# A change to a kernel

A Trainium2 kernel in raw Bass for eight cores. Each change is traced through the code before it is run; then its result is given, and at the end why.

## The inputs

From the reference program:

~~~python
D_MODEL = 1024
BATCH = 8
SEQ = 2048
DEPTH = 1
DEC_BATCH = 128
DEC_SEQ = 1
PAST_LEN = 8192
D_MIX = D_MODEL
D_REC = D_MIX // 2
N_REC_BLOCKS = 8
REC_BLOCK = D_REC // N_REC_BLOCKS
CONV_W = 4
LRU_C = 8.0
N_HEADS = 8
HEAD_DIM = 64
N_KV_HEADS = 2
GQA_GROUP = N_HEADS // N_KV_HEADS
D_ATTN = N_HEADS * HEAD_DIM
D_KV = N_KV_HEADS * HEAD_DIM
WINDOW = 128
ATTN_BLOCK = 128
D_FF = -(-8 * D_MODEL // (3 * 256)) * 256
D_IN = 2 * D_REC + D_ATTN + 2 * D_KV
IN_SPLITS = (D_REC, 2 * D_REC, 2 * D_REC + D_ATTN, 2 * D_REC + D_ATTN + D_KV)
EPS = 1e-6
def setup_inputs(seed: int = 0) -> dict:
    key = jax.random.key(seed)
    ks = jax.random.split(key, 24)
    f32 = jnp.float32
    w_buf = min(WINDOW, PAST_LEN)
    def nrm(k, shape, scale):
        return jax.random.normal(k, shape, f32) * scale
    def gain(k, shape):
        return 1.0 + 0.05 * jax.random.normal(k, shape, f32)
    a0 = jax.random.uniform(ks[14], (DEPTH, D_REC), f32, 0.9, 0.999)
    s = a0 ** (1.0 / LRU_C)
    lru_lambda = jnp.log(s) - jnp.log1p(-s)
    return {
        'x_prompt': nrm(ks[0], (BATCH, SEQ, D_MODEL), 1.0),
        'x_sample': nrm(ks[1], (DEC_BATCH, DEC_SEQ, D_MODEL), 1.0),
        'cache_k_win': nrm(ks[2], (DEPTH, DEC_BATCH, w_buf, N_KV_HEADS, HEAD_DIM), 1.0),
        'cache_v_win': nrm(ks[3], (DEPTH, DEC_BATCH, w_buf, N_KV_HEADS, HEAD_DIM), 1.0),
        'state_conv': nrm(ks[4], (DEPTH, DEC_BATCH, CONV_W - 1, D_REC), 1.0),
        'state_h': nrm(ks[5], (DEPTH, DEC_BATCH, D_REC), 0.5),
        'norm1_g': gain(ks[6], (DEPTH, D_MODEL)),
        'w_in': nrm(ks[7], (DEPTH, D_MODEL, D_IN), D_MODEL ** -0.5),
        'conv_w': nrm(ks[8], (DEPTH, CONV_W, D_REC), CONV_W ** -0.5),
        'conv_b': nrm(ks[9], (DEPTH, D_REC), 0.02),
        'gate_a_w': nrm(ks[10], (DEPTH, N_REC_BLOCKS, REC_BLOCK, REC_BLOCK), REC_BLOCK ** -0.5),
        'gate_a_b': nrm(ks[11], (DEPTH, D_REC), 0.02),
        'gate_x_w': nrm(ks[12], (DEPTH, N_REC_BLOCKS, REC_BLOCK, REC_BLOCK), REC_BLOCK ** -0.5),
        'gate_x_b': nrm(ks[13], (DEPTH, D_REC), 0.02),
        'lru_lambda': lru_lambda,
        'attn_sinks': nrm(ks[15], (DEPTH, N_HEADS), 0.5),
        'rec_norm_g': gain(ks[16], (DEPTH, D_REC)),
        'attn_norm_g': gain(ks[17], (DEPTH, D_ATTN)),
        'w_out': nrm(ks[18], (DEPTH, D_MIX, D_MODEL), D_MIX ** -0.5),
        'norm2_g': gain(ks[19], (DEPTH, D_MODEL)),
        'w_gate': nrm(ks[20], (DEPTH, D_MODEL, D_FF), D_MODEL ** -0.5),
        'w_up': nrm(ks[21], (DEPTH, D_MODEL, D_FF), D_MODEL ** -0.5),
        'w_down': nrm(ks[22], (DEPTH, D_FF, D_MODEL), D_FF ** -0.5),
        'final_norm_g': gain(ks[23], (D_MODEL,)),
    }
~~~

## The kernel

This version passes the check below. Parts that the changes do not touch are left out, as marked.

~~~python
from contextlib import ExitStack
import numpy as np
import concourse.bass as bass
import concourse.mybir as mybir
from concourse.bass_utils import run_bass_kernel_spmd
F32 = mybir.dt.float32
BF16 = mybir.dt.bfloat16
AF = mybir.ActivationFunctionType
ALU = mybir.AluOpType
AX = mybir.AxisListType
NCORES = 8
D = 1024
SEQ = 2048
NSMP = 16
DFF = 2816
NF = 22
HF = 11
EPS = 1e-6
TT = 512
NT = 4
NEG = -30000.0
SHARED = {
    "pe_smp": ("s_front", "s_z", "s_bd", "s_qt", "s_sc", "s_st", "s_pt", "s_pv", "s_gram", "s_wo"),
# ... lines 24 to 35 stand in the diff
    def __init__(self):
        self.value, self.step, self.first = {}, {}, True
    def start(self, nc, stack):
        self.nc, self.stack = nc, stack
        self.sems, self.count = {}, {}
        self.now, self.first = (-2, 0), not self.value
    def sem(self, name):
        if name not in self.sems:
            self.sems[name] = self.stack.enter_context(self.nc.semaphore("s_" + name))
        return self.sems[name]
    def done(self, name, *key, by=1):
        s = SEM_OF.get(name, name)
        self.count[s] = self.count.get(s, 0) + by
        self.value[(name, key)] = s, self.count[s]
        self.step[(name, key)] = self.now
        return self.sem(s), by
    def landed(self, name, *key):
        return self.done(name, *key, by=16)
    def after(self, name, *key):
        assert (name, key) in self.value or self.first, (name, key)
        s, value = self.value.get((name, key), (SEM_OF.get(name, name), 1))
        assert self.step.get((name, key), self.now) <= self.now, (name, key, self.step[(name, key)], self.now)
        return self.sem(s), value
# ... lines 59 to 64 left out
    def wait_ge(self, sem, value):
        if self.seen.get(sem.name, 0) < value:
            self.seen[sem.name] = value
            self.engine.wait_ge(sem, value)
class Banks:
# ... lines 70 to 74 left out
    def take(self, key, freed, among):
        i = min(range(among), key=self.since)
        assert self.since(i) <= self.tally.now, (key, self.tally.now, self.free)
        before, self.free[i] = self.free[i], freed
        self.place[key] = i
# ... lines 80 to 88 stand in the diff
          "wout": (39, 41, 51, 60), "n2": (53, 55, 57, 62), "n1": (29, 38, 48, 56), "xres": (12, 13, 14, 15)}
STARTS = {-1: {"kv": 9, "q": 10, "rg": (8, 20), "rstat": 35, "att": (12, 15, 18, 21, 24, 27, 30, 33), "tail": (37, 38, 39, 40),
               "wout": (42, 43, 44, 45), "n2": (44, 45, 46, 47), "n1": (26, 31, 36, 41)},
          0: {"kv": 0, "q": 1, "rg": (4, 18), "rstat": 33, "att": (10, 15, 20, 26, 34, 37, 40, 46), "tail": (36, 37, 45, 54),
# ... lines 93 to 98 left out
def timetable(t):
    u, plan = t + 1, []
    def task(start, stages, name, *args):
        plan.append((start, stages, name, args))
# ... lines 103 to 117 left out
    if t == -1:
        for s in range(4):
            task(s, 5, "norm", "n1", 0, s)
        task(4, 5, "norm", "sn", 0, 0)
# ... lines 122 to 138 stand in the diff
        at = STARTS[t]
        task(at["kv"], 5, "kv", u)
        for c in range(4):
            task(at["q"] + c, 2, "q", u, c)
        for pair in range(2):
# ... lines 144 to 157 left out
    for j in range(NSLOT[t]):
        side = [(name, j - start, *args) for start, stages, name, args in plan if 0 <= j - start < stages]
        ffn = [("ffn", j, t)] if 0 <= t < NT else []
# ... lines 161 to 165 left out
def emit(nc, T, places):
    done, landed, after, latest = T.done, T.landed, T.after, T.latest
    st = ExitStack()
    T.start(nc, st)
    def din(name, shape, dt=F32):
        return nc.dram_tensor(name, list(shape), dt, kind="ExternalInput").ap()
    def dout(name, shape):
        return nc.dram_tensor(name, list(shape), F32, kind="ExternalOutput").ap()
    xp_d = din("xp", [SEQ, D]); xs_d = din("xs", [NSMP, D])
# ... lines 175 to 182 stand in the diff
    ident_d = din("ident", [128, 128])
    mask_d = din("mask", [128, 2, 256])
    yp_d = dout("y_p", [SEQ, D]); ys_d = dout("y_s", [NSMP, D])
    pk_d = dout("p_k", [128, 128]); pv_d = dout("p_v", [128, 128])
# ... lines 187 to 203 stand in the diff
    GB = sb("GB", [128, 2, D])
    COLS = sb("COLS", [128, 64]); DER = sb("DER", [128, 32]); NSINK = sb("NSINK", [128, 8])
    PW = sb("PW", [128, 2])
    RES = [sb(f"RES{i}", [128, 4, D]) for i in range(2)]
# ... lines 208 to 211 left out
    FFT = sb("FFT", [128, HF * 512], BF16)
    TH = sb("TH", [128, 2, 512])
    XR = [sb(f"XR{i}", [128, 516]) for i in range(2)]
    XC = [sb(f"XC{i}", [128, 512]) for i in range(2)]
# ... lines 216 to 228 left out
    O2 = sb("O2", [128, 512], BF16)
    SM = sb("SM", [128, 96])
    XSMP = sb("XSMP", [NSMP, D])
    XTS = [sb(f"XTS{i}", [128, 8, NSMP], BF16) for i in range(2)]
    SZ = sb("SZ", [128, 560])
    FFTS = SZ[:, 0:176].bitcast(BF16).rearrange("p (f b) -> p f b", f=NF)
# ... lines 235 to 255 left out
    FB = [psum(f"FB{i}", [128, 512]) for i in range(4)]
    MB = Banks([psum(f"MB{i}", [128, 512]) for i in range(4)] + FB, places, T)
    STG = [RES[1][:, i, :] for i in range(4)]
# ... lines 259 to 262 left out
    def norm_of(kind, u, s):
        if kind in ("sn", "n2s", "fs"):
            a = {"sn": 76, "n2s": 78, "fs": 80}[kind]
            return XSMP[:, :], NSMP, a, a + 1, {"sn": None, "n2s": 0, "fs": 1}[kind]
        a = {"n1": 0, "n2": 8, "f": 16}[kind] + s
        src = XSTG[:, :] if kind == "n1" and u else RES[u % 2][:, s, :]
# ... lines 269 to 274 stand in the diff
        for t in range(-1, NT + 1):
            for n, (name, k, *args) in enumerate(timetable(t)):
                T.now = (t, n)
                if name in steps:
                    steps[name](k, *args)
    def pe_program(e):
# ... lines 281 to 287 left out
        def norm(k, kind, u, s):
            if k == 3 and kind not in ("f", "fs"):
                R = norm_of(kind, u, s)[1]
                pe.wait_ge(*after("xn", kind, u, s))
                pe.wait_ge(*after("idb"))
                ps = bf(take(("nt", kind, u, s), "xt", kind, u, s))
                x = XN[XNSLOT[(kind, u, s)]]
                for c in range(8):
                    ins = e.transpose(ps[:, c * 128:c * 128 + R], x[0:R, c * 128:(c + 1) * 128], IDB[0:R, 0:R])
# ... lines 297 to 303 stand in the diff
            ins.then_inc(*done("win", *key))
        def kv(k, u):
            if k == 0:
                pe.wait_ge(*after("xt", "n1", u, 3))
# ... lines 308 to 314 stand in the diff
                        ins = e.matmul(ps[:, i * 128:(i + 1) * 128], XT1[:, c, i * 128:(i + 1) * 128], WIN[:, V_, c, :], start=(c == 0), stop=(c == 7))
                ins.then_inc(*done("win", "v", u))
            if k == 2 and u == NT - 1:
# ... lines 318 to 321 left out
        def q(k, u, c):
            if k == 0:
                chunk(Q_ + c, ("q", u, c), "qb", u, c)
        def rg(k, u, a):
# ... lines 326 to 334 stand in the diff
                if u == 0:
                    pe.wait_ge(*after("bdx_c"))
                ps = take(("r", u, c), "tr", u, c)
                e.matmul(ps[:, :], BDA[:, c, :], XCB[c % 2][:, :], start=True, stop=True).then_inc(*done("bda", u, c))
            if k in (5, 7):
                c = a if k == 5 else b
# ... lines 341 to 349 stand in the diff
                ps = take(("gram", u), "gram", u, 3)
                for s in range(4):
# ... lines 352 to 355 left out
        def att(k, u, m):
            i, cp = m // 2, m % 2
            if k == 0:
                pe.wait_ge(*after("qb", u, 2 * cp + 1))
                pe.wait_ge(*after("kt", u))
                if u == 0:
                    pe.wait_ge(*after("l_mask"))
                    pe.wait_ge(*after("kvinit"))
                var = 1 if u == 0 and i == 0 else 0
                banks = [take(("sc", u, m, g), "exp", u, m, 2 * g + 1) for g in range(2)]
                k0 = blk(u, i) * 128
# ... lines 367 to 388 left out
        def tail(k, u, i):
            if k == 3:
                pe.wait_ge(*after("o2", u, i))
# ... lines 392 to 395 left out
        def wout(k, u, s):
            if k == 0:
                pe.wait_ge(*after("att", u, s))
                pe.wait_ge(*after("rec", u, 3))
                if u == 0:
                    pe.wait_ge(*after("woutc", 21))
                for dh in range(2):
                    ps = take(("wo", u, s, dh), "wo", u, s, dh)
                    for c in range(8):
                        x = (REC if c < 4 else ATT)[:, c % 4, s * 128:(s + 1) * 128]
                        ins = e.matmul(ps[:, :], x, WOUT[:, c, dh * 512:(dh + 1) * 512], start=(c == 0), stop=(c == 7))
                    ins.then_inc(*done("wout", u, s, dh))
        def ffn_smp(h, pair, n):
# ... lines 409 to 428 stand in the diff
                elif t or h:
                    pe.wait_ge(*(after("add", t, 0, 1, ib) if h else after("add", t - 1, 1, 1, ib)))
# ... lines 431 to 437 stand in the diff
                    ffn_smp(h, fl // 2, 2)
                return
            d = jj - 22
            if t == RT and d == 0:
# ... lines 442 to 455 stand in the diff
                ins.then_inc(*done("piece", p))
            if t == RT:
                if pc == 0:
                    take(("sd", h, dh), "s_add", h, dh)
# ... lines 460 to 466 stand in the diff
                pe.wait_ge(*after("s_ff", h, pair))
                ps = bf(take(("sft", h, pair), "s_ffts", h, pair))
                for q2 in range(2 if pair < 5 else 1):
                    ins = e.transpose(ps[:, q2 * NSMP:(q2 + 1) * NSMP], SFF[:, q2, :], IDB[0:NSMP, 0:NSMP])
                ins.then_inc(*done("s_ft", h, pair))
        def smp(_, k):
# ... lines 473 to 481 stand in the diff
                for c in range(8):
                    ins = e.matmul(ps[0:NSMP, :].rearrange("p (h j) -> p h j", h=4), XTS[0][:, c, :], WIN[:, Q_:Q_ + 4, c, :], start=(c == 0), stop=(c == 7))
# ... lines 484 to 545 left out
            if k in (25, 26, 27, 28):
                dh, n = divmod(k - 25, 2)
# ... lines 548 to 553 left out
    def act_program(e):
        T.now = (-2, 0)
        act = Waits(e)
        def norm(k, kind, u, s):
# ... lines 558 to 581 left out
        def kv(k, u):
# ... lines 583 to 594 left out
        def rg(k, u, a):
# ... lines 596 to 648 left out
        def tail(k, u, i):
# ... lines 650 to 656 left out
        def ffn(j, t):
            h, jj = divmod(j, 34)
            if jj < 22 and jj % 2:
                fl = jj // 2
                f = HF * h + fl
                act.wait_ge(*after("gate", t, f))
                if f >= 2:
                    act.wait_ge(*after("ffm", t, f - 2))
                e.activation(TH[:, f % 2, :], FB[2 * fl % 4][:, :], AF.Tanh, scale=0.5).then_inc(*done("th", t, f))
        def sffn(k, h, pair):
            n = 2 if pair < 5 else 1
            if k == 0:
                act.wait_ge(*after("s_up", h, pair))
                if h or pair:
                    act.wait_ge(*after("s_ff", *((h, pair - 1) if pair else (0, 5))))
                g = MB.of(("su", h, pair))[0:NSMP, :].rearrange("p (q g j) -> p q g j", q=2, g=2)
                e.activation(STH[:, 0:n, :], g[:, 0:n, 0, :], AF.Tanh, scale=0.5).then_inc(*done("s_fth", h, pair))
            if k == 3:
                act.wait_ge(*after("s_ft", h, pair))
# ... lines 676 to 684 stand in the diff
                act.wait_ge(*after("l_sst"))
                ps = MB.of(("s_front",))[:, 0:128].rearrange("p (g c b) -> p g c b", g=2, c=4)
                e.copy(SXR, ps[:, 0]).then_inc(*done("s_xr"))
                e.activation(SGX, ps[:, 1], AF.Gelu_apprx_tanh).then_inc(*done("s_gx"))
            if k == 2:
                act.wait_ge(*after("s_z", 0))
                e.activation(ZQ, MB.of(("s_zq",))[0:NSMP, :], AF.Identity, scale=0.125).then_inc(*done("s_zq"))
# ... lines 692 to 737 left out
    def dve_program(e):
        T.now = (-2, 0)
        dve = Waits(e)
        def norm(k, kind, u, s):
# ... lines 742 to 744 left out
            dve.wait_ge(*after("rs", kind, u, s))
            if kind in ("f", "fs"):
                dve.wait_ge(*after("l_gb"))
                e.scalar_tensor_tensor(src, src, SM[0:R, ro:ro + 1], GB[0:R, g, :], ALU.mult, ALU.mult).then_inc(*done("y", kind, u, s))
# ... lines 749 to 754 left out
            if g is None:
                e.tensor_scalar(XN[x][0:R, :], src, SM[0:R, ro:ro + 1], None, ALU.mult).then_inc(*done("xn", kind, u, s))
            else:
# ... lines 758 to 766 stand in the diff
            e.tensor_copy(BDX[:], XT2F[:, 1]).then_inc(*done("bdx_c"))
        def kv(k, u):
            if k == 1:
                dve.wait_ge(*after("win", "k", u))
                if u == 0:
                    dve.wait_ge(*after("kvinit"))
# ... lines 773 to 780 left out
        def rg(k, u, a):
            b = a + 1
            if k in (2, 3):
                c = a if k == 2 else b
                xr, xc = XR[c % 2], XC[c % 2]
# ... lines 786 to 817 left out
        def rstat(k, u):
# ... lines 819 to 823 left out
        def att(k, u, m):
# ... lines 825 to 847 left out
            if k == 6:
# ... lines 849 to 852 left out
                e.tensor_tensor(den, ps[:, :, 64], SM[:, o + 8:o + 12], ALU.add).then_inc(*done("den0", u, m))
# ... lines 854 to 856 left out
                if u or i >= 4:
                    before = (u, i - 2) if i >= 2 else (u - 1, i + 2)
                    dve.wait_ge(*after("sq", "o", *before))
                    dve.wait_ge(*after("o2", *before))
                dst = o1_of(u, i).rearrange("p (c g d) -> p g c d", c=4, g=2)[:, :, 2 * cp:2 * cp + 2, :]
# ... lines 862 to 874 stand in the diff
                    dve.wait_ge(*after("wout", u, s, dh))
                    e.scalar_tensor_tensor(x, MB.of(("wo", u, s, dh))[:, :], SM[:, 36 + s:37 + s], x, ALU.mult, ALU.add).then_inc(*done("wo", u, s, dh))
        def ffn(j, t):
            h, jj = divmod(j, 34)
            if jj <= 22 and jj >= 2 and jj % 2 == 0:
                fl = jj // 2 - 1
                f = HF * h + fl
                dve.wait_ge(*after("th", t, f))
                dve.wait_ge(*after("up", t, f))
                e.scalar_tensor_tensor(TH[:, f % 2, :], TH[:, f % 2, :], 1.0, FB[(2 * fl + 1) % 4][:, :], ALU.add, ALU.mult).then_inc(*done("thu", t, f))
                dve.wait_ge(*after("thu", t, f))
                e.scalar_tensor_tensor(FFT[:, fl * 512:(fl + 1) * 512], FB[2 * fl % 4][:, :], 0.5, TH[:, f % 2, :], ALU.mult, ALU.mult).then_inc(*done("ffm", t, f))
        def adds(k, t, h, dh):
            for s in range(4):
                x = RES[t % 2][:, s, dh * 512:(dh + 1) * 512]
                dve.wait_ge(*after("acc", t, h, dh, s))
                if h:
                    dve.wait_ge(*after("add", t, 0, dh, s))
# ... lines 893 to 899 stand in the diff
        def sffn(k, h, pair):
            n = 2 if pair < 5 else 1
            if k == 1:
                g = MB.of(("su", h, pair))[0:NSMP, :].rearrange("p (q g j) -> p q g j", q=2, g=2)
                dve.wait_ge(*after("s_fth", h, pair))
                e.scalar_tensor_tensor(STH[:, 0:n, :], STH[:, 0:n, :], 1.0, g[:, 0:n, 1, :], ALU.add, ALU.mult).then_inc(*done("s_fy", h, pair))
                dve.wait_ge(*after("s_fy", h, pair))
                if h or pair:
                    dve.wait_ge(*after("s_ft", *((h, pair - 1) if pair else (0, 5))))
                e.scalar_tensor_tensor(SFF[:, 0:n, :], g[:, 0:n, 0, :], 0.5, STH[:, 0:n, :], ALU.mult, ALU.mult).then_inc(*done("s_ff", h, pair))
        def smp(_, k):
            cols4 = lambda ap: ap.unsqueeze(2).broadcast_to([128, 4, NSMP])
            if k == 3:
                dve.wait_ge(*after("l_sst"))
                dve.wait_ge(*after("s_xr"))
                for j in range(4):
# ... lines 916 to 918 left out
                    e.tensor_tensor(STMP, src, cols4(COLS[:, j:16:4]), ALU.mult).then_inc(*done("s_cv", 2 * j))
# ... lines 920 to 985 left out
            if k in (26, 27, 28, 29):
                dh, n = divmod(k - 26, 2)
# ... lines 988 to 994 left out
        e.tensor_copy(IDB[:], IDF[:]).then_inc(*done("idb"))
        dve.wait_ge(*after("l_cols"))
        e.tensor_scalar(NSINK[:, 0:8], COLS[:, 48:56], -1.0, None, ALU.mult).then_inc(*done("nsink"))
        e.tensor_scalar(DER[:, 0:8], COLS[:, 20:28], 0.5, None, ALU.mult).then_inc(*done("der0"))
        dve.wait_ge(*after("der_l"))
        e.tensor_scalar(DER[:, 8:12], DER[:, 24:28], -4.0, None, ALU.mult).then_inc(*done("der_c", 0))
        e.tensor_scalar(DER[:, 12:16], DER[:, 24:28], -8.0, None, ALU.mult).then_inc(*done("der_c", 1))
# ... lines 1002 to 1004 left out
    def pool_program(e):
        T.now = (-2, 0)
        pool = Waits(e)
        def power(dst, src, n, scale, eps, expo, names, *key):
            e.tensor_scalar(src, src, scale, eps, ALU.mult, ALU.add).then_inc(*done(names[0], *key))
            pool.wait_ge(*after(names[0], *key))
            col = PW[0:src.shape[0], expo:expo + 1]
            e.tensor_tensor(dst, src, col if n == 1 else col.broadcast_to([src.shape[0], n]), ALU.pow).then_inc(*done(names[1], *key))
        def norm(k, kind, u, s):
# ... lines 1014 to 1017 left out
        def rg(k, u, a):
            if k in (11, 12):
# ... lines 1020 to 1022 left out
                e.tensor_tensor(TI[c % 2][:, :], TI[c % 2][:, :], TR[c % 2][:, :], ALU.mult).then_inc(*done("u", u, c))
            if k in (13, 14):
                c = a + k - 13
                pool.wait_ge(*after("hs", u, c))
                pool.wait_ge(*after("gx", u, c))
                if u:
                    pool.wait_ge(*after("wout", u - 1, 3, 1))
                e.tensor_tensor(REC[:, c, :], GX[c % 2][:, :], TI[c % 2][:, :], ALU.mult).then_inc(*done("rec", u, c))
        def rstat(k, u):
            if k == 2:
# ... lines 1033 to 1042 stand in the diff
                r = SM[:, 28 + i:29 + i]
# ... lines 1044 to 1066 stand in the diff
        e.memset(HCAR[:], 0.0).then_inc(*done("init"))
        e.memset(KT[:, 0:128], 0.0).then_inc(*done("kvinit"))
        e.memset(VTOK[:, 7, :, 0:64], 0.0).then_inc(*done("kvinit"))
# ... lines 1070 to 1110 stand in the diff
                e.dma_start(out=SMALL[:, 192:256], in_=h0t_d.rearrange("p c b -> p (c b)")).then_inc(*landed("l_sst"))
                for n in range(2):
                    e.dma_start(out=KCT[n], in_=ckt_d[:, 8 * n:8 * n + 8, :]).then_inc(*landed(f"l_kct{n}", n))
                e.dma_start(out=VC[0], in_=cvt_d[:, 0:8, :]).then_inc(*landed("l_vc0", 0))
        def copies(k):
            e.dma_start(out=scc_d, in_=sc_d[:, 1:3, :]).then_inc(*landed("o_smp", 2))
            e.dma_start(out=sk_d[:, 0:127, :], in_=ck_d[:, 1:128, :]).then_inc(*landed("o_smp", 3))
            e.dma_start(out=sv_d[:, 0:127, :], in_=cv_d[:, 1:128, :]).then_inc(*landed("o_smp", 4))
        def smp(_, k):
            if k == 4:
                sp.wait_ge(*after("s_zk"))
                e.dma_start(out=sk_d[:, 127, :], in_=ZKV[:, 0:128]).then_inc(*landed("o_smp", 0))
                e.dma_start(out=sv_d[:, 127, :], in_=ZKV[:, 128:256]).then_inc(*landed("o_smp", 1))
                e.dma_start(out=scx_d, in_=SXR).then_inc(*landed("o_scx"))
            if k == 8:
                sp.wait_ge(*after("s_sc", 0, 1))
                e.dma_start(out=VC[1], in_=cvt_d[:, 8:16, :]).then_inc(*landed("l_vc1", 1))
            if k == 12:
                sp.wait_ge(*after("s_h"))
                e.dma_start(out=sho_d, in_=SHS).then_inc(*landed("o_sh"))
        def norm(k, kind, u, s):
# ... lines 1132 to 1137 left out
        def xres(k, u, s):
            if u == 1 and s < 3:
                sp.wait_ge(*(after("s_sc", 1, 1) if s == 1 else after("s_pv")))
            elif u == 1:
                sp.wait_ge(*after("s_res", 1, 1))
                sp.wait_ge(*after("o_sh"))
                sp.wait_ge(*after("o_scx"))
            else:
                sp.wait_ge(*after(f"o_y{s}", u - 2))
            e.dma_start(out=RES[u % 2][:, s, :], in_=xp_d[u * TT + s * 128:u * TT + (s + 1) * 128, :]).then_inc(*landed(f"l_res{s}", u))
        def xstg(k, u, s):
            if s or u > 1:
                sp.wait_ge(*after("xn", "n1", *((u, s - 1) if s else (u - 1, 3))))
            if u == 2 and s == 0:
                sp.wait_ge(*after("s_pt"))
            e.dma_start(out=XSTG[:, :], in_=xp_d[u * TT + s * 128:u * TT + (s + 1) * 128, :]).then_inc(*landed("l_xstg", u, s))
        def kv(k, u):
            if k == 4 and u == NT - 1:
                sp.wait_ge(*after("kvo", 0))
                e.dma_start(out=pk_d, in_=KVOUT[:, 0, :]).then_inc(*landed("o_kv", 0))
                e.dma_start(out=pv_d, in_=KVOUT[:, 1, :]).then_inc(*landed("o_kv", 1))
        def wout(k, u, s):
            if k == 1 and u == NT - 1 and s == 3:
                sp.wait_ge(*after("hcar", u, 3))
# ... lines 1162 to 1176 stand in the diff
            e.dma_start(out=RES[0][:, s, :], in_=xp_d[s * 128:(s + 1) * 128, :]).then_inc(*landed(f"l_res{s}", 0))
# ... lines 1178 to 1185 stand in the diff
        sp.wait_ge(*after("o_kv", 3))
        sp.wait_ge(*after("o_smp", 4))
        sp.wait_ge(*after("o_scx"))
        sp.wait_ge(*after("o_sh"))
# ... lines 1190 to 1203 left out
def _host_consts():
    ident = np.eye(128, dtype=np.float32)
# ... lines 1206 to 1209 left out
    mask = np.stack([np.concatenate([prev, own], 1), np.concatenate([np.full((128, 128), NEG, np.float32), own], 1)], 1)
# ... lines 1211 to 1218 left out
def kernel(x_prompt, x_sample, cache_k_win, cache_v_win, state_conv, state_h,
# ... lines 1220 to 1224 left out
        _CACHE["nc"] = build_program()
    nc = _CACHE["nc"]
    ident, mask = _host_consts()
# ... lines 1228 to 1238 stand in the diff
        for c in range(4):
            bd[n, 0:64, c, 0:64] = w[2 * c]
            bd[n, 64:128, c, 64:128] = w[2 * c + 1]
    cols = np.zeros((128, 64), np.float32)
# ... lines 1243 to 1252 left out
    sinks = f32(attn_sinks).reshape(8)
    for cp in range(2):
        for g in range(2):
# ... lines 1256 to 1262 stand in the diff
    sc = f32(state_conv)[0]; sh = f32(state_h)[0]
    in_maps = []
    for c in range(NCORES):
# ... lines 1266 to 1279 left out
    return tuple(np.ascontiguousarray(o, dtype=np.float32) for o in out)
~~~

## The check

Each version is built for the chip and then run in the instruction-level simulator with its race detector on. The run must end, and the outputs must be finite and agree with the reference within bounds. A version can fail by a data race, a semaphore race, a deadlock, NaN or inf, wrong values, a read of memory that it has not written, or a refusal by the build. The simulator fills memory that was never written with NaN and refuses most reads of bytes that still belong to an earlier tile. The race detector takes semaphore waits and drains, with what follows from them, as order. Queue order serves between TensorE's matmuls and transposes, except in the row-tile case below; on another engine it does not order a compute instruction's write after an earlier compute instruction's read, whatever the distance. It also counts as data races, when nothing orders them, two engines on one PSUM bank and 32-partition quadrant, reads included; two matmuls from different row tiles of one tiling mode into one bank and quadrant; and two Pool instructions in which different Q7 cores both read or both write the same 16 partitions, the cores being counted from each operand's start partition. A wait on an engine's compute instruction covers its earlier compute instructions. Most reads of SBUF or PSUM bytes last written under another tensor's name are refused, padding included.

## Change 1, to the kernel above

~~~diff
--- before.py
+++ after.py
@@ -24,12 +24,12 @@
     "act_smp": ("s_xr", "s_gx", "s_zq", "s_zk", "s_qts", "s_sts", "s_s", "s_e", "s_en", "s_pts", "s_atts", "s_xcb", "s_th", "s_ea", "s_ea2", "s_be", "s_fth", "s_ffts"),
     "dve_smp": ("s_cv", "s_rb", "s_k1", "s_u1", "s_h0", "s_h", "s_u", "s_rec", "s_n", "s_sn", "s_d", "s_p", "s_pd", "s_res", "s_fy", "s_ff", "s_add", "s_gr"),
     "pool_smp": ("s_rv", "s_rs"),
-    "dve_prep": ("idb", "nsink", "der0", "der_c", "der", "bda_c", "bdx_c", "winc"),
-    "act_prep": ("der_e", "der_l", "woutc"),
-    "pool_prep": ("init", "kvinit"),
+    "dve_prep": ("idb", "nsink", "der0", "der_c", "der", "bda_c", "bdx_c"),
+    "act_prep": ("der_e", "der_l"),
+    "pool_prep": ("init", "kvinit", "woutc"),
     "dve_conv": ("halo_in", "conv", "halo"),
     "dve_attn": ("nm0", "nm", "sd", "den0", "den"),
-    "pool_root": ("rv", "rs", "av", "ap", "ratio", "gv", "gr", "gs"),
+    "pool_root": ("rv", "rs", "av", "ap", "gv", "gr", "gs"),
 }
 SEM_OF = {name: sem for sem, names in SHARED.items() for name in names}
 class Tally:
@@ -80,9 +80,13 @@
         return self.tiles[i], before
     def of(self, key):
         return self.tiles[self.place.get(key, 0)]
-XR_, GR_, Q_, K_, V_ = 0, 4, 8, 12, 13
-WIN_ORDER = (0, 1, 12, 13, 8, 9, 10, 11, 4, 5, 2, 3, 6, 7)
-WIN_SLOT = (7, 7, 8, 9, 10, 11, 12, 13, 13, 14, 15, 16, 17, 18)
+XR_, K_, V_, Q_, GR_ = (0, 1, 10, 11), 2, 3, 4, (8, 9, 12, 13)
+NLOAD = 14
+WIN_LOAD = [(4 * g, 4, 2 * k) for g in range(3) for k in range(4)] + [(12, 2, 4 * k) for k in range(2)]
+WIN_WHOLE = tuple((3, 7, 11, 13)[c // 4] for c in range(14))
+WIN_SLOT = (4, 4, 5, 5, 6, 6, 7, 7, 9, 10, 11, 12, 13, 14)
+NW = 9
+UNITS = 68
 NSLOT = {-1: 52, 0: 68, 1: 68, 2: 68, 3: 68, 4: 9}
 RT = 1
 STEADY = {"kv": 0, "q": 1, "rg": (4, 16), "rstat": 31, "att": (10, 17, 20, 27, 32, 37, 42, 46), "tail": (34, 35, 45, 54),
@@ -122,17 +126,14 @@
         for n in range(14):
             task(WIN_SLOT[n], 1, "winc", n)
         for k in range(8):
-            task(21 + 2 * k, 1, "winc", 14 + k)
+            task(16 + 2 * k, 1, "woutc", 14 + k)
         task(10, 1, "bds")
-        for q0 in range(2 * (HF + 12)):
-            task(16 + q0 // 2, 1, "cast", q0)
-        task(NSLOT[-1] - 1, 1, "lead", 0)
+        task(15, 1, "lead", 0)
         task(NSLOT[-1] - 4, 1, "lead", 1)
     if t == 0:
         for k, slot in enumerate(SMP_SLOT):
             task(slot, 1, "smp", k)
         task(N2S_SLOT, 5, "norm", "n2s", 0, 0)
-        task(20, 1, "lead", 2)
     if t == 2:
         task(20, 1, "copies")
     if u < NT:
@@ -175,8 +176,8 @@
     ck_d = din("ck", [NSMP, 128, 128]); cv_d = din("cv", [NSMP, 128, 128])
     ckt_d = din("ckt", [128, NSMP, 128]); cvt_d = din("cvt", [128, NSMP, 128])
     sct_d = din("sct", [128, 12, NSMP]); h0t_d = din("h0t", [128, 4, NSMP]); sc_d = din("sc", [NSMP, 3, 512])
-    win_d = din("w_in", [14, 128, 8, 128]); wout_d = din("w_out", [8, 128, D])
-    wgu_d = din("w_gu", [NF, 128, 2, 8, 128]); wdn_d = din("w_dn", [2, 2, 128, HF * 512])
+    win_d = din("w_in", [NLOAD, 128, 1024]); wout_d = din("w_out", [8, 128, D])
+    wf_d = din("w_ffn", [UNITS, 128, 1024])
     bd_d = din("bd", [2, 128, 4, 128])
     cols_d = din("cols", [128, 64])
     gb_d = din("gbc", [128, 2, D])
@@ -187,17 +188,14 @@
     pc_d = dout("p_conv", [128, 4, 3]); ph_d = dout("p_h", [128, 4])
     sk_d = dout("s_k", [NSMP, 128, 128]); sv_d = dout("s_v", [NSMP, 128, 128])
     scc_d = dout("s_cc", [NSMP, 2, 512]); scx_d = dout("s_cx", [128, 4, NSMP]); sho_d = dout("s_h", [128, 4, NSMP])
-    wgu_s = nc.dram_tensor("wgu_scr", [NF, 128, 2, 1024 + 32], BF16, kind="Internal").ap()
-    wd_s = nc.dram_tensor("wd_scr", [2, 2, 6, 128, 1024 + 32], BF16, kind="Internal").ap()
+    wf_s = nc.dram_tensor("wf_scr", [UNITS, 128, 1024], BF16, kind="Internal").ap()
     def sb(name, shape, dt=F32):
         return st.enter_context(nc.sbuf_tensor(name, list(shape), dt))
     def psum(name, shape, dt=F32):
         return st.enter_context(nc.psum_tensor(name, list(shape), dt))
     WIN = sb("WIN", [128, 14, 8, 128], BF16)
     WOUT = sb("WOUT", [128, 8, D], BF16)
-    NWGU, NWD = 3, 3
-    WGUB = sb("WGUB", [128, NWGU, 2048], BF16)
-    WDB = sb("WDB", [128, NWD, 1024], BF16)
+    WF = sb("WF", [128, NW, 1024], BF16)
     BDA = sb("BDA", [128, 4, 128], BF16); BDX = sb("BDX", [128, 4, 128], BF16)
     IDF = sb("IDF", [128, 128]); IDB = sb("IDB", [128, 128], BF16)
     MASK = sb("MASK", [128, 2, 256], BF16)
@@ -269,6 +267,26 @@
         return src, 128, a, a + 4, {"n1": None, "n2": 0, "f": 1}[kind]
     def o1_of(u, i):
         return O1[i][:, :] if i < 2 else TH[:, i - 2, :] if u == 0 else O1[i - 2][:, :]
+    def unit(n):
+        t, j = divmod(n, UNITS)
+        h, jj = divmod(j, 34)
+        return (t, h, jj // 2, jj % 2, None, None) if jj < 22 else (t, h, None, None, (jj - 22) // 6, (jj - 22) % 6)
+    def width(n):
+        return 512 if unit(n)[5] == 5 else 1024
+    def unit_landed(n):
+        return (f"wf{n % NW}" if n >= UNITS else f"wfc{n % NW}"), n
+    def unit_used(n):
+        t, h, fl, gu, dh, pc = unit(n)
+        if fl is not None:
+            return ("s_up", h, fl // 2) if t == RT else (("gate", "up")[gu], t, HF * h + fl)
+        return ("acc", t, h, dh, 3) if pc == 5 and t != RT else ("piece", n)
+    def used_slot(n):
+        t, h, fl, gu, dh, pc = unit(n)
+        if fl is None or t != RT:
+            return n
+        return t * UNITS + 34 * h + min(4 * (fl // 2) + 3, 22)
+    def reload_at(g):
+        return [n + NW for n in range(max(g - 6, 0), g) if used_slot(n) == g - 1 and n + NW < NT * UNITS]
     def blk(u, i):
         return (4 * u + i) % 8
     def walk(e, steps):
@@ -297,7 +315,8 @@
                 ins.then_inc(*done("norm_t", kind, u, s))
         def chunk(ch, key, *freed):
             if key[1] == 0:
-                pe.wait_ge(*after("winc", WIN_ORDER.index(ch)))
+                pe.wait_ge(*after("winc", WIN_WHOLE[ch] - 1))
+                pe.wait_ge(*after("winc", WIN_WHOLE[ch]))
             ps = take(key, *freed)
             for c in range(8):
                 ins = e.matmul(ps[:, :], WIN[:, ch, c, :], XT1[:, c, :], start=(c == 0), stop=(c == 7))
@@ -308,7 +327,7 @@
                 chunk(K_, ("k", u), "kt", u)
             if k == 1:
                 if u == 0:
-                    pe.wait_ge(*after("winc", WIN_ORDER.index(V_)))
+                    pe.wait_ge(*after("winc", WIN_WHOLE[V_]))
                 ps = take(("v", u), *(("kvo", 1) if u == NT - 1 else ("vtok", u)))
                 for i in range(4):
                     for c in range(8):
@@ -326,9 +345,9 @@
             b = a + 1
             if k == 0:
                 pe.wait_ge(*after("xt", "n1", u, 3))
-                chunk(XR_ + a, ("xr", u, a), "xr", u, a)
+                chunk(XR_[a], ("xr", u, a), "xr", u, a)
             if k == 1:
-                chunk(XR_ + b, ("xr", u, b), "xr", u, b)
+                chunk(XR_[b], ("xr", u, b), "xr", u, b)
             if k in (4, 6):
                 c = a if k == 4 else b
                 pe.wait_ge(*after("xcb", u, c))
@@ -341,9 +360,9 @@
                 ps = take(("i", u, c), "ti", u, c)
                 e.matmul(ps[:, :], BDX[:, c, :], XCB[c % 2][:, :], start=True, stop=True).then_inc(*done("bdx", u, c))
             if k == 8:
-                chunk(GR_ + a, ("gr", u, a), "gx", u, a)
+                chunk(GR_[a], ("gr", u, a), "gx", u, a)
             if k == 9:
-                chunk(GR_ + b, ("gr", u, b), "gx", u, b)
+                chunk(GR_[b], ("gr", u, b), "gx", u, b)
         def rstat(k, u):
             if k == 0:
                 pe.wait_ge(*after("rec", u, 3))
@@ -409,20 +428,24 @@
             pe.wait_ge(*after("xt", "n2s", 0, 0))
             ps = take(("su", h, pair), "s_ff", h, pair)
             for q2 in range(n):
-                w = WGUB[:, (RT * NF + HF * h + 2 * pair + q2) % NWGU, :].rearrange("p (g k j) -> p g k j", g=2, k=8)
-                for c in range(8):
-                    ins = e.matmul(ps[0:NSMP, q2 * 256:(q2 + 1) * 256].rearrange("p (g j) -> p g j", g=2), XTS[1][:, c, :], w[:, :, c, :], start=(c == 0), stop=(c == 7))
+                a = (RT * UNITS + 34 * h + 2 * (2 * pair + q2)) % NW
+                o = ps[0:NSMP, q2 * 256:(q2 + 1) * 256].rearrange("p (g j) -> p g j", g=2)
+                if a + 1 < NW:
+                    for c in range(8):
+                        ins = e.matmul(o, XTS[1][:, c, :], WF[:, a:a + 2, c * 128:(c + 1) * 128], start=(c == 0), stop=(c == 7))
+                if a + 1 == NW:
+                    for g, slot in enumerate((a, 0)):
+                        for c in range(8):
+                            ins = e.matmul(o[:, g], XTS[1][:, c, :], WF[:, slot, c * 128:(c + 1) * 128], start=(c == 0), stop=(c == 7))
             ins.then_inc(*done("s_up", h, pair))
         def ffn(j, t):
             h, jj = divmod(j, 34)
             if jj < 22:
                 fl, gu = divmod(jj, 2)
                 f = HF * h + fl
-                n = t * NF + f
                 if not jj and not h:
                     pe.wait_ge(*after("xt", "n2", t, 3))
-                if not gu:
-                    pe.wait_ge(*after(f"wgu{n % NWGU}", n))
+                pe.wait_ge(*after(*unit_landed(t * UNITS + j)))
                 ib = (2 * fl + gu) % 4
                 if fl >= 2:
                     pe.wait_ge(*after("ffm", t, f - 2))
@@ -431,7 +454,7 @@
                 elif MB.free[4 + ib]:
                     pe.wait_ge(*after(*MB.free[4 + ib]))
                 for c in range(8):
-                    w = WGUB[:, n % NWGU, (gu * 8 + c) * 128:(gu * 8 + c + 1) * 128]
+                    w = WF[:, (t * UNITS + j) % NW, c * 128:(c + 1) * 128]
                     ins = e.matmul(FB[ib][:, :], w, XT2[:, c, :], start=(c == 0), stop=(c == 7))
                 ins.then_inc(*done(("gate", "up")[gu], t, f))
                 if t == RT and gu and fl % 2:
@@ -442,14 +465,14 @@
                 ffn_smp(h, 5, 1)
             dh, pc = divmod(d, 6)
             fls = [x for x in (2 * pc, 2 * pc + 1) if x < HF]
-            p = (t * 2 + h) * 12 + d
-            pe.wait_ge(*after(f"wd{p % NWD}", p))
+            p = t * UNITS + j
+            pe.wait_ge(*after(*unit_landed(p)))
             for s in ((2, 3, 0, 1) if d == 0 else (0, 1, 2, 3)):
                 if pc == 0:
                     pe.wait_ge(*(after("add", t, h, 0, s) if dh else after("ffm", t, HF * h + (9 if s >= 2 else 10))))
                 for q2, fl in enumerate(fls):
                     pe.wait_ge(*after("ffm", t, HF * h + fl))
-                    ins = e.matmul(FB[s][:, :], FFT[:, fl * 512 + s * 128:fl * 512 + (s + 1) * 128], WDB[:, p % NWD, q2 * 512:(q2 + 1) * 512], start=(fl == 0), stop=(fl == HF - 1))
+                    ins = e.matmul(FB[s][:, :], FFT[:, fl * 512 + s * 128:fl * 512 + (s + 1) * 128], WF[:, p % NW, q2 * 512:(q2 + 1) * 512], start=(fl == 0), stop=(fl == HF - 1))
                 if pc == 5:
                     ins.then_inc(*done("acc", t, h, dh, s))
             if pc < 5 and t != RT:
@@ -460,7 +483,7 @@
                 ps = MB.of(("sd", h, dh))
                 for q2, fl in enumerate(fls):
                     pe.wait_ge(*after("s_ffts", h, fl // 2))
-                    ins = e.matmul(ps[0:NSMP, :], FFTS[:, HF * h + fl, :], WDB[:, p % NWD, q2 * 512:(q2 + 1) * 512], start=(fl == 0), stop=(fl == HF - 1))
+                    ins = e.matmul(ps[0:NSMP, :], FFTS[:, HF * h + fl, :], WF[:, p % NW, q2 * 512:(q2 + 1) * 512], start=(fl == 0), stop=(fl == HF - 1))
                 ins.then_inc(*done("piece", p))
         def sffn(k, h, pair):
             if k == 2:
@@ -473,9 +496,9 @@
             if k == 0:
                 pe.wait_ge(*after("xt", "sn", 0, 0))
                 ps = take(("s_front",), "s_gx")
-                for ch in range(8):
+                for n, ch in enumerate(XR_ + GR_):
                     for c in range(8):
-                        ins = e.matmul(ps[:, ch * NSMP:(ch + 1) * NSMP], WIN[:, ch, c, :], XTS[0][:, c, :], start=(c == 0), stop=(c == 7))
+                        ins = e.matmul(ps[:, n * NSMP:(n + 1) * NSMP], WIN[:, ch, c, :], XTS[0][:, c, :], start=(c == 0), stop=(c == 7))
                 ins.then_inc(*done("s_front"))
             if k == 1:
                 ps = take(("s_zq",), "s_zq")
@@ -676,9 +699,12 @@
                 f = HF * h + 2 * pair
                 e.copy(FFTS[:, f:f + n, :], bf(MB.of(("sft", h, pair)))[:, 0:n * NSMP].rearrange("p (q b) -> p q b", q=n)).then_inc(*done("s_ffts", h, pair))
         def winc(k, n):
-            if n >= 14:
+            if n >= 8:
                 act.wait_ge(*after(f"l_stg{n % 4}", n))
-                e.activation(WOUT[:, n - 14, :], STG[n % 4], AF.Identity, scale=COLS[:, 32 + n - 14:33 + n - 14]).then_inc(*done("woutc", n))
+                ch, w, k0 = WIN_LOAD[n]
+                for r in range(8 // w):
+                    e.activation(WIN[:, ch:ch + w, k0 + r, :], STG[n % 4][:, r * w * 128:(r + 1) * w * 128].rearrange("p (c j) -> p c j", c=w), AF.Identity,
+                                 scale=COLS[:, 40 + k0 + r:41 + k0 + r]).then_inc(*done("winc", n))
         def smp(_, k):
             if k == 1:
                 act.wait_ge(*after("s_front"))
@@ -758,9 +784,12 @@
                 dve.wait_ge(*after("l_gb"))
                 e.scalar_tensor_tensor(XN[x][0:R, :], src, SM[0:R, ro:ro + 1], GB[0:R, g, :], ALU.mult, ALU.mult).then_inc(*done("xn", kind, u, s))
         def winc(k, n):
-            if n < 14:
+            if n < 8:
                 dve.wait_ge(*after(f"l_stg{n % 4}", n))
-                e.tensor_tensor(WIN[:, WIN_ORDER[n], :, :], STG[n % 4].rearrange("p (k j) -> p k j", k=8), COLS[:, 40:48].unsqueeze(2).broadcast_to([128, 8, 128]), ALU.mult).then_inc(*done("winc", n))
+                ch, w, k0 = WIN_LOAD[n]
+                for r in range(8 // w):
+                    e.tensor_scalar(WIN[:, ch:ch + w, k0 + r, :], STG[n % 4][:, r * w * 128:(r + 1) * w * 128].rearrange("p (c j) -> p c j", c=w),
+                                    COLS[:, 40 + k0 + r:41 + k0 + r], None, ALU.mult).then_inc(*done("winc", n))
         def bds(k):
             dve.wait_ge(*after("l_bd"))
             e.tensor_copy(BDA[:], XT2F[:, 0]).then_inc(*done("bda_c"))
@@ -862,13 +891,14 @@
                 e.tensor_tensor(dst, ps[:, :, 0:64].rearrange("p (g c) d -> p g c d", g=2), den.rearrange("p (g c) -> p g c", g=2).unsqueeze(3).broadcast_to([128, 2, 2, 64]), ALU.mult).then_inc(*done("o1", u, m))
         def tail(k, u, i):
             if k == 2:
-                dve.wait_ge(*after("ratio", u, i))
+                dve.wait_ge(*after("ap", u, i))
+                dve.wait_ge(*after("gs", u))
                 if i or u:
                     dve.wait_ge(*after("o_t", *((u, i - 1) if i else (u - 1, 3))))
-                e.tensor_scalar(O2[:, :], o1_of(u, i), SM[:, 28 + i:29 + i], None, ALU.mult).then_inc(*done("o2", u, i))
+                e.tensor_scalar(O2[:, :], o1_of(u, i), SM[:, 28 + i:29 + i], SM[:, 40 + i:41 + i], ALU.mult, ALU.mult).then_inc(*done("o2", u, i))
         def wout(k, u, s):
             if k == 1:
-                dve.wait_ge(*after("gs", u))
+                dve.wait_ge(*after("gr", u))
                 dve.wait_ge(*after(f"l_res{s}", u))
                 for dh in range(2):
                     x = RES[u % 2][:, s, dh * 512:(dh + 1) * 512]
@@ -893,7 +923,7 @@
                 e.tensor_tensor(x, FB[s][:, :], x, ALU.add).then_inc(*done("add", t, h, dh, s))
             if t == RT:
                 x = XSMP[:, dh * 512:(dh + 1) * 512]
-                dve.wait_ge(*after("piece", RT * 24 + h * 12 + dh * 6 + 5))
+                dve.wait_ge(*after("piece", RT * UNITS + h * 34 + 22 + dh * 6 + 5))
                 if h:
                     dve.wait_ge(*after("s_add", 0, dh))
                 e.tensor_tensor(x, MB.of(("sd", h, dh))[0:NSMP, :], x, ALU.add).then_inc(*done("s_add", h, dh))
@@ -1033,10 +1063,11 @@
                 pool.wait_ge(*after("gram", u, 3))
                 if u:
                     pool.wait_ge(*after("wo", u - 1, 3, 1))
+                    pool.wait_ge(*after("o2", u - 1, 3))
                 e.tensor_scalar(SM[:, 32:36], SM[:, 32:36], 1.0 / 512, EPS, ALU.mult, ALU.add).then_inc(*done("gv", u))
                 pool.wait_ge(*after("gv", u))
+                e.tensor_tensor(SM[:, 40:44], SM[:, 32:36], PW[:, 1:2].broadcast_to([128, 4]), ALU.pow).then_inc(*done("gs", u))
                 e.tensor_tensor(SM[:, 36:40], SM[:, 32:36], PW[:, 0:1].broadcast_to([128, 4]), ALU.pow).then_inc(*done("gr", u))
-                e.tensor_tensor(SM[:, 40:44], SM[:, 32:36], PW[:, 1:2].broadcast_to([128, 4]), ALU.pow).then_inc(*done("gs", u))
         def tail(k, u, i):
             if k == 1:
                 pool.wait_ge(*after("sq", "o", u, i))
@@ -1044,23 +1075,27 @@
                 if u:
                     pool.wait_ge(*after("o2", u - 1, i))
                 power(r, SM[:, 24 + i:25 + i], 1, 1.0 / 512, EPS, 0, ("av", "ap"), u, i)
-                pool.wait_ge(*after("ap", u, i))
-                e.tensor_tensor(r, r, SM[:, 40 + i:41 + i], ALU.mult).then_inc(*done("ratio", u, i))
         def smp(_, k):
             if k == 24:
                 pool.wait_ge(*after("s_gr", 1))
                 power(SM[0:NSMP, 82:84], SM[0:NSMP, 82:84], 2, 1.0 / 512, EPS, 0, ("s_rv", "s_rs"))
-        def cast(k, q0):
-            if q0 == 0:
-                pool.wait_ge(*after("winc", 9))
-            h, q0 = divmod(q0, HF + 12)
-            if q0 < HF:
-                f = HF * h + q0
-                e.dma_start(out=wgu_s[f, :, :, 0:1024], in_=wgu_d[f].rearrange("p g k j -> p g (k j)")).then_inc(*landed(f"c_wgu{f}"))
-            else:
-                dh, pc = divmod(q0 - HF, 6)
-                w = 1024 if pc < 5 else 512
-                e.dma_start(out=wd_s[h, dh, pc, :, 0:w], in_=wdn_d[h, dh, :, pc * 1024:pc * 1024 + w]).then_inc(*landed(f"c_wd{h}{dh}{pc}"))
+        def woutc(k, n):
+            pool.wait_ge(*after(f"l_stg{n % 4}", n))
+            e.tensor_scalar(WOUT[:, n - 14, :], STG[n % 4], COLS[:, 32 + n - 14:33 + n - 14], None, ALU.mult).then_inc(*done("woutc", n))
+        def load(n):
+            if n >= NW:
+                pool.wait_ge(*after(*unit_used(n - NW)))
+                pool.wait_ge(*after(f"st{n % NW}", n - NW))
+            e.dma_start(out=WF[:, n % NW, 0:width(n)], in_=wf_d[n, :, 0:width(n)]).then_inc(*landed(*unit_landed(n)))
+        def lead(k, what):
+            if what == 0:
+                pool.wait_ge(*after("l_stg1", 13))
+                for n in range(NW):
+                    load(n)
+        def ffn(j, t):
+            for n in reload_at(t * UNITS + j):
+                if n < UNITS:
+                    load(n)
         e.memset(PW[:, 0:1], -0.5).then_inc(*done("pw", 0))
         e.memset(PW[:, 1:2], 0.5).then_inc(*done("pw", 1))
         e.memset(HALO[:], 0.0).then_inc(*done("init"))
@@ -1070,41 +1105,34 @@
         e.memset(VTOK[:, :, :, 64:65], 1.0).then_inc(*done("kvinit"))
         e.dma_start(out=MASK[:], in_=mask_d).then_inc(*landed("l_mask"))
         pool.wait_ge(*after("pw", 1))
-        walk(e, {"norm": norm, "rg": rg, "rstat": rstat, "tail": tail, "smp": smp, "cast": cast})
+        walk(e, {"norm": norm, "rg": rg, "rstat": rstat, "tail": tail, "smp": smp, "woutc": woutc, "lead": lead, "ffn": ffn})
     XT2F = XT2[:, :, :].rearrange("p k t -> p (k t)").bitcast(F32).rearrange("p (n c j) -> p n c j", n=4, c=4)
     def sp_program(e):
         T.now = (-2, 0)
         sp = Waits(e)
         def load_w(n):
-            e.dma_start(out=STG[n % 4], in_=(win_d[WIN_ORDER[n]].rearrange("p k j -> p (k j)") if n < 14 else wout_d[n - 14])).then_inc(*landed(f"l_stg{n % 4}", n))
-        def load_gu(n):
-            m = n - NWGU
-            if m >= 0:
-                sp.wait_ge(*(after("s_up", (m % NF) // HF, m % HF // 2) if m // NF == RT else after("up", m // NF, m % NF)))
-            sp.wait_ge(*after(f"c_wgu{n % NF}"))
-            e.dma_start(out=WGUB[:, n % NWGU, :].rearrange("p (g j) -> p g j", g=2), in_=wgu_s[n % NF, :, :, 0:1024]).then_inc(*landed(f"wgu{n % NWGU}", n))
-        def load_d(p):
-            m = p - NWD
-            th, d = divmod(p, 12)
-            dh, pc = divmod(d, 6)
-            w = 1024 if pc < 5 else 512
-            if m >= 0:
-                sp.wait_ge(*(after("acc", m // 24, m // 12 % 2, m // 6 % 2, 3) if m % 6 == 5 and m // 24 != RT else after("piece", m)))
-            sp.wait_ge(*after(f"c_wd{th % 2}{dh}{pc}"))
-            e.dma_start(out=WDB[:, p % NWD, 0:w], in_=wd_s[th % 2, dh, pc, :, 0:w]).then_inc(*landed(f"wd{p % NWD}", p))
+            e.dma_start(out=STG[n % 4], in_=(win_d[n] if n < 14 else wout_d[n - 14])).then_inc(*landed(f"l_stg{n % 4}", n))
+        def load(n):
+            sp.wait_ge(*after(*unit_used(n - NW)))
+            sp.wait_ge(*after(f"st{n % UNITS % NW}", n % UNITS))
+            if n - NW < UNITS:
+                sp.wait_ge(*after(f"st{n % NW}", n - NW))
+            e.dma_start(out=WF[:, n % NW, 0:width(n)], in_=wf_s[n % UNITS, :, 0:width(n)]).then_inc(*landed(*unit_landed(n)))
+        def store(n):
+            sp.wait_ge(*after(*unit_landed(n)))
+            e.dma_start(out=wf_s[n, :, 0:width(n)], in_=WF[:, n % NW, 0:width(n)]).then_inc(*landed(f"st{n % NW}", n))
         def winc(k, n):
+            sp.wait_ge(*after("winc", n))
+            load_w(n + 4)
+            if n == 4:
+                e.dma_start(out=XT2F[:, 0:2], in_=bd_d.rearrange("n p c j -> p n c j")).then_inc(*landed("l_bd"))
+        def woutc(k, n):
             if n + 4 < 22:
-                sp.wait_ge(*(after("winc", n) if n < 14 else after("woutc", n)))
+                sp.wait_ge(*after("woutc", n))
                 load_w(n + 4)
-            if n == 10:
+            if n == 17:
                 e.dma_start(out=GB[:], in_=gb_d).then_inc(*landed("l_gb"))
         def lead(k, what):
-            if what == 0:
-                for n in range(NWGU - 1):
-                    load_gu(n)
-            if what == 2:
-                for p in range(NWD - 1):
-                    load_d(p)
             if what == 1:
                 sp.wait_ge(*after("woutc", 21))
                 e.dma_start(out=SMALL[:, 0:192], in_=sct_d.rearrange("p j b -> p (j b)")).then_inc(*landed("l_sst"))
@@ -1162,15 +1190,12 @@
                 e.dma_start(out=pc_d, in_=HALO[:]).then_inc(*landed("o_kv", 2))
                 e.dma_start(out=ph_d, in_=HCAR[:]).then_inc(*landed("o_kv", 3))
         def ffn(j, t):
-            h, jj = divmod(j, 34)
-            if jj < 22 and jj % 2:
-                n = t * NF + HF * h + jj // 2
-                if n + NWGU - 1 < NT * NF:
-                    load_gu(n + NWGU - 1)
-            if jj >= 22:
-                p = (t * 2 + h) * 12 + jj - 22
-                if p + NWD - 1 < NT * 24:
-                    load_d(p + NWD - 1)
+            g = t * UNITS + j
+            if g < UNITS:
+                store(g)
+            for n in reload_at(g):
+                if n >= UNITS:
+                    load(n)
         e.dma_start(out=IDF[:], in_=ident_d).then_inc(*landed("l_idf"))
         e.dma_start(out=COLS[:], in_=cols_d).then_inc(*landed("l_cols"))
         for s in range(4):
@@ -1178,8 +1203,7 @@
         e.dma_start(out=XSMP[:, :], in_=xs_d).then_inc(*landed("l_xsmp"))
         for n in range(4):
             load_w(n)
-        e.dma_start(out=XT2F[:, 0:2], in_=bd_d.rearrange("n p c j -> p n c j")).then_inc(*landed("l_bd"))
-        walk(e, {"winc": winc, "lead": lead, "copies": copies, "smp": smp, "norm": norm, "xres": xres, "xstg": xstg, "kv": kv, "wout": wout, "ffn": ffn})
+        walk(e, {"winc": winc, "woutc": woutc, "lead": lead, "copies": copies, "smp": smp, "norm": norm, "xres": xres, "xstg": xstg, "kv": kv, "wout": wout, "ffn": ffn})
         for s in range(4):
             sp.wait_ge(*after(f"o_y{s}", NT - 1))
         sp.wait_ge(*after("o_ys"))
@@ -1228,11 +1252,22 @@
     perm = np.concatenate([np.arange(h * 64, (h + 1) * 64) for c in range(4) for h in (c, c + 4)])
     wi = f32(w_in)[0]
     wi = np.concatenate([wi[:, :1024], wi[:, 1024:1536][:, perm], wi[:, 1536:]], 1)
-    win_h = wi.reshape(8, 128, 14, 128).transpose(2, 1, 0, 3)
+    col = lambda c: wi[:, c * 128:(c + 1) * 128]
+    order = (0, 1, 12, 13, 8, 9, 10, 11, 4, 5, 2, 3, 6, 7)
+    win_h = np.zeros((NLOAD, 128, 1024), np.float32)
+    for n, (ch, w, k0) in enumerate(WIN_LOAD):
+        for r in range(8 // w):
+            for c in range(w):
+                win_h[n, :, (r * w + c) * 128:(r * w + c + 1) * 128] = col(order[ch + c])[(k0 + r) * 128:(k0 + r + 1) * 128]
     wo = f32(w_out)[0]
     wo = np.concatenate([wo[:512], wo[512:][perm]], 0).reshape(8, 128, D)
-    wgu = np.stack([f32(w_gate)[0], f32(w_up)[0]], 0).reshape(2, 8, 128, NF, 128).transpose(3, 2, 0, 1, 4)
-    wdn = f32(w_down)[0].reshape(2, HF, 128, 2, 512).transpose(0, 3, 2, 1, 4).reshape(2, 2, 128, HF * 512)
+    wgu = np.stack([f32(w_gate)[0], f32(w_up)[0]], 0).reshape(2, 8, 128, NF, 128).transpose(3, 0, 2, 1, 4).reshape(2, 2 * HF, 128, 1024)
+    wdn = f32(w_down)[0].reshape(2, HF, 128, 2, 512)
+    wf = np.zeros((2, 34, 128, 1024), np.float32)
+    wf[:, :22] = wgu
+    for dh in range(2):
+        for fl in range(HF):
+            wf[:, 22 + 6 * dh + fl // 2, :, (fl % 2) * 512:(fl % 2 + 1) * 512] = wdn[:, fl, :, dh]
     bd = np.zeros((2, 128, 4, 128), np.float32)
     for n, g in enumerate((gate_a_w, gate_x_w)):
         w = f32(g)[0]
@@ -1256,7 +1291,7 @@
             for cc in range(2):
                 cols[:, 48 + 4 * cp + 2 * g + cc] = sinks[2 * cp + cc + 4 * g]
     gbc = np.ascontiguousarray(np.stack([np.broadcast_to(f32(g).reshape(1, D), (128, D)) for g in (norm2_g, final_norm_g)], 1))
-    shared = {"w_in": win_h, "w_out": wo, "w_gu": wgu, "w_dn": wdn, "bd": bd, "cols": cols, "gbc": gbc, "ident": ident, "mask": mask}
+    shared = {"w_in": win_h, "w_out": wo, "w_ffn": wf.reshape(UNITS, 128, 1024), "bd": bd, "cols": cols, "gbc": gbc, "ident": ident, "mask": mask}
     shared = {k: np.ascontiguousarray(v) for k, v in shared.items()}
     xp = f32(x_prompt); xs = f32(x_sample)[:, 0, :]
     ck = f32(cache_k_win)[0].reshape(128, 128, 128); cv = f32(cache_v_win)[0].reshape(128, 128, 128)
~~~

### Trace

1. The diff, hunk by hunk.
- `SHARED`: `winc` leaves `dve_prep`, `woutc` moves to `pool_prep`, `ratio` goes.
- Constants: new chunk numbering, `WIN_LOAD`, `WIN_WHOLE`, 9 `WF` slots, 68 units per tile.
- Timetable: `winc` slots are earlier, `woutc` is a new task, `cast` goes, `lead` 0 moves to slot 15.
- DRAM and SBUF: `w_ffn` and `wf_scr` replace the old pairs; `WF` replaces `WGUB` and `WDB`.
- Helpers `unit`, `unit_used`, `used_slot`, `reload_at` are added.
- PE: new chunk waits, `WF` operands, a paired sample matmul.
- ACT: `winc` for n >= 8, on `WIN`. DVE: `winc` for n < 8; `tail` takes two pointer scalars.
- Pool: `gs` before `gr`, no `ratio`, `woutc`, casting loads.
- SP: `load_w`, `load`, `store`, new `winc` and `woutc`; `l_bd` moves after `winc` 4.
- Host: weights repacked.

2. Weight layout. `WIN_LOAD` gives n=0..3 chunks 0-3 with k0 0,2,4,6; n=8..11 chunks 8-11; n=12,13 chunks 12-13 with k0 0 and 4. The host fills `(r*w+c)*128` from `col(order[ch+c])` rows k0+r, and the engine reads `rearrange("p (c j)")` at r*w*128. These match. `order` puts XR at 0,1,10,11, K at 2, V at 3, Q at 4-7, GR at 8,9,12,13, as the new constants say.

3. FFN ring, first trips. Does a reload overwrite a unit too early? Pool issues units 0..8 at `lead`. At g=1 `reload_at` gives unit 9, which waits `unit_used(0)` = gate 0 and `st0` for unit 0. SP runs `store(0)` at slot 0 after its landing. Both slot users are therefore finished, and the loop has no circular wait.

4. Ring, middle and last. For t=1, units 68..71 have `used_slot` 71, so g=72 reloads 77..80 behind `s_up` (0,0). Units 88 and 89 (fl 10) map to slot 90, reloaded at g=91; the window g-6 reaches 85. SP loads wait the scratch store of `n % UNITS`, and for n < 77 also the store reading the old slot. The last reload obeys `n + NW < 272`. One load per slot semaphore is in flight at a time, because each waits for the use of its predecessor.

5. Sample matmul. For h=0 the first unit is 68, so a = 5 and slots 5,6 are one slice `[128,2,128]`. When a = 8 the two slots 8 and 0 go as separate groups; the first group is complete before the second's `start`, so clearing the bank's written bits loses nothing.

6. `tail`: `SM[:, 28+i]` and `SM[:, 40+i]` are both fp32, legal as two pointer scalars sharing a dtype. The waits are `ap` and `gs`. The next write of columns 40-43 waits `o2` (u-1, 3). `wout` waits `gr`, which writes 36-39. Closed.

7. The removed entry in `SHARED`. Which semaphore does `winc` use? `done` computes `s = SEM_OF.get(name, name)`, so the key n plays no part and everything named `winc` shares one semaphore. DVE increments it for n=0..7 and ACT for n=8..13. In the version before, only DVE did. The counter `self.count[s]` goes up in the order in which the programs are emitted, not in order of n.

8. Number of increments. Each n < 12 has w=4, so 8//w = 2 operations with one increment each. Loads 12 and 13 have w=2, so 4 each. DVE gives 16; ACT gives 4*2 + 2*4 = 16.

9. Case one: ACT is emitted before DVE, the order in which the program functions stand (`pe`, `act`, `dve`, `pool`, `sp`). ACT's values are 8→2, 9→4, 10→6, 11→8, 12→12, 13→16. DVE then continues: 0→18, 1→20, up to 7→32.

10. Running case one. SP issues loads 0..3 up front, then `sp.wait_ge(*after("winc", n))` with n=0 asks for 18 before `load_w(4)`. DVE handles loads 0..3 and brings the semaphore to 8. DVE n=4 waits for load 4, which SP has not issued. ACT n=8 waits for load 8, which SP issues only after its wait on `winc` 4. Nothing can raise the semaphore from 8 to 18. SP, DVE and ACT wait for ever, on every schedule.

11. Case two: DVE is emitted first. DVE's values are 2..16 and ACT's 8→18 up to 13→32. Is ACT n=8 held until DVE n=7 is done? Load 8 needs SP's wait for `winc` 4 (value 10) only. ACT's own queue passes `sn` work whose `xn` comes from DVE before `winc` 6 and 7 at slot 7. No printed line orders ACT 8 after DVE 5..7. SP's wait for `winc` 5 at 12 can then be met by ACT's increments instead of DVE's: a semaphore race, and load 9 could overwrite `STG[1]` before DVE has read load 5.

12. Which case holds is in the left-out lines 1190 to 1203, where the programs are attached to engines. The second emission does not mend either one: `start` clears `count`, the same order gives the same numbers, and `after` takes them from `value`. The extra wait on `WIN_WHOLE[ch] - 1` in `chunk` reads the same counter.

13. Remaining places. `woutc` is wholly on Pool after the memsets, so its shared `pool_prep` counts are consistent; SP's `load_w(18)` waits `woutc` 14. The casting loads are on Pool, the software-descriptor queue, where the Trainium skill puts casts. `l_bd` now lands after `winc` 4 and before `bds`, which waits for it. `piece` keys 68+34h+22+6dh+5 match `p` in PE.

14. Weighing. The ring, the sample matmul and the scalar change all close. The `winc` semaphore with increments from two engines is wrong in either emission order: a certain stall if ACT is emitted first, a semaphore race if DVE is. The definition order favours the first, so the forecast is a deadlock in the weight preparation, with the semaphore race as the alternative.

Verdict before the run: it deadlocks (chance of passing: 5 in 100).

### Result

The version deadlocked.

~~~text
DeadlockException: Deadlock detected!
simulate(): machine quiescent with 5 timeline(s) still parked — deadlock:
  Core 0: ACT waits for PE, PE waits for ACT.
  Core 0: ACT is stuck at I-5396 (EventSemaphore, just before kernel.py:625): s_win (Sem105) is 0 and must be >= 1. PE I-102 (Matmult, kernel.py:322) would add 1, but comes 9 instructions after I-93, where PE is stuck; 56 more instructions would add to it.
  Core 0: PE is stuck at I-93 (EventSemaphore, just before kernel.py:322): s_winc (Sem104) is 8 and must be >= 22. ACT I-5399 (Activation, kernel.py:706) would add 1, but comes 3 instructions after I-5396, where ACT is stuck; 23 more instructions would add to it.
  Core 0: PL is stuck at I-8625 (EventSemaphore, just before kernel.py:1089): s_l_stg1 (Sem175) is 16 and must be >= 64. SP I-9221 (DMACopy, kernel.py:1114) would add 16, but comes 3 instructions after I-9218, where SP is stuck; 4 more instructions would add to it.
  Core 0: SP is stuck at I-9218 (EventSemaphore, just before kernel.py:1114): s_winc (Sem104) is 8 and must be >= 18. ACT I-5399 (Activation, kernel.py:706) would add 1, but comes 3 instructions after I-5396, where ACT is stuck; 23 more instructions would add to it.
  Core 0: DVE is stuck at I-6671 (EventSemaphore, just before kernel.py:791): s_l_stg0 (Sem174) is 16 and must be >= 32. SP I-9219 (DMACopy, kernel.py:1114) would add 16, but comes 1 instruction after I-9218, where SP is stuck; 4 more instructions would add to it.
~~~

## Trying a fix

Steps 7, 9 and 10 found this fault in the ACT-first case. `s_winc` stands at 8; SP needs 18 for load 0 and PE 22 for load 2, since ACT's 16 increments are counted first. ACT's and DVE's loads need separate semaphores; choosing by key preserves every `winc` wait.

~~~diff
--- before.py
+++ after.py
@@ -33,4 +33,5 @@
 }
 SEM_OF = {name: sem for sem, names in SHARED.items() for name in names}
+SEM_OF.update({("winc", (n,)): "act_prep" for n in range(8, 14)})
 class Tally:
     def __init__(self):
@@ -45,5 +46,5 @@
         return self.sems[name]
     def done(self, name, *key, by=1):
-        s = SEM_OF.get(name, name)
+        s = SEM_OF.get((name, key), SEM_OF.get(name, name))
         self.count[s] = self.count.get(s, 0) + by
         self.value[(name, key)] = s, self.count[s]
@@ -54,5 +55,5 @@
     def after(self, name, *key):
         assert (name, key) in self.value or self.first, (name, key)
-        s, value = self.value.get((name, key), (SEM_OF.get(name, name), 1))
+        s, value = self.value.get((name, key), (SEM_OF.get((name, key), SEM_OF.get(name, name)), 1))
         assert self.step.get((name, key), self.now) <= self.now, (name, key, self.step[(name, key)], self.now)
         return self.sem(s), value
~~~

DVE now counts loads 0 to 7 alone as 2 to 16, and ACT counts loads 8 to 13 on its own `act_prep`. Each group of chunks is prepared by one engine, so the wait on `WIN_WHOLE` covers all its loads. No semaphore is added. The remaining risk is a fault that the stall hid, such as a left-out wait on `gs` that needed the old order after `gr`, or one in the new ring. A pass is more likely than not. Chance of passing: 75 in 100.

The patched version passed the check.

The run confirms that the stall is gone, and the check found no other fault behind it; the patched version was not run on a chip. The patch cures the fault: the split of the casts and every `winc` wait stay, and no order is added. That only ACT increments `act_prep` rests partly on left-out lines, where `der_e` and `der_l` are made. The forecast's risk of a left-out wait on `gs` was a guess and did not show.

## Why change 1 failed

The rule comes from the code: `done` numbers the targets of one counter in the order of emission, so a wait stands for its own event only if the increments numbered up to its target come before the later-numbered ones, or the later-numbered ones come after the wait. Here ACT's 16 are numbered before DVE's first, but cannot come before it. Before the change DVE made every `winc` increment, so its own queue kept the two orders the same.

A chip would hang too (not run); the Trainium skill's page on hangs names unsatisfiable semaphore waits as a cause.

The trace in hindsight. The forecast was right, by the real cause. Steps 7 to 10 decided it. Step 9's order rested on left-out lines and on the order in which the functions stand; the message settles it. Step 10 holds ACT at load 8; the message shows it parked sooner, on `s_win`, with PE and Pool parked as well. Step 11's semaphore race belongs to the other emission order, was not run, and leaned on unseen lines; the patched version leaves no room for it, since DVE's casts count on `winc` and ACT's on `act_prep`.

To carry over. When work that increments one named counter is split between two engines, compare the order in which the targets are numbered with the order in which the increments can happen. Check too whether the later-numbered engine must run before the earlier one can.
